# A change to a kernel

A Trainium2 kernel in Tile. Each change is traced through the code before it is run; then its result is given, and at the end why.

## The inputs

From the reference program:

~~~python
D_MODEL = 1024
BATCH = 1
SEQ = 1024
DEPTH = 2
CHUNK = 64
RW_HEAD_DIM = 64
RW_WIDTH = D_MODEL // 2
RW_HEADS = RW_WIDTH // RW_HEAD_DIM
DECAY_LORA = 64
AAA_LORA = 64
AT_HEAD_DIM = 64
AT_WIDTH = D_MODEL // 2
AT_HEADS = AT_WIDTH // AT_HEAD_DIM
LEFT_CHUNKS = 8
BAND_CHUNKS = LEFT_CHUNKS + 1
REL_CLIP = 2 * CHUNK
SG_CHUNK = 128
SG_WIDTH = D_MODEL
SG_GROUPS = 8
SG_GROUP_DIM = SG_WIDTH // SG_GROUPS
SHIFT_WIDTH = 3 * RW_WIDTH + DECAY_LORA + AAA_LORA
EVEN_IN = SHIFT_WIDTH + RW_WIDTH + 4 * AT_WIDTH
EVEN_MIX = RW_WIDTH + AT_WIDTH
ODD_IN = 3 * SG_WIDTH
RMS_EPS = 1e-6
LN_EPS = 1e-5
GN_EPS = 64e-5
NEG_INF = -1e30
kernel_name = "hybrid_rwkv7_chunkattn_gmlp_encoder"
_first_inputs = setup_inputs
_narrow_inputs = setup_inputs
~~~

The reference program's inputs, by name, type and shape:

~~~text
x: float32 [1, 1024, 1024]
norm_g: float32 [2, 1024]
w_in_e: float32 [1, 1024, 4224]
shift_mu: float32 [1, 1664]
rw_w0: float32 [1, 512]
rw_w2: float32 [1, 64, 512]
rw_a0: float32 [1, 512]
rw_a2: float32 [1, 64, 512]
rw_kk: float32 [1, 512]
rw_ka: float32 [1, 512]
rw_rk: float32 [1, 8, 64]
rw_lnx_g: float32 [1, 512]
rw_lnx_b: float32 [1, 512]
att_bias: float32 [1, 8, 257]
w_out_e: float32 [1, 1024, 1024]
w_in_o: float32 [1, 1024, 3072]
sg_ln_g: float32 [1, 1024]
sg_ln_b: float32 [1, 1024]
sg_w: float32 [1, 8, 128, 128]
sg_b: float32 [1, 8, 128]
w_out_o: float32 [1, 1024, 1024]
final_g: float32 [1024]
~~~

## The kernel

This version passes the check below. Parts that the changes do not touch are left out, as marked.

~~~python
from contextlib import ExitStack
import concourse.bass as bass
import concourse.tile as tile
from concourse import bass_utils, mybir
from concourse.masks import make_identity
from concourse._compat import with_exitstack
F32 = mybir.dt.float32
F32R = mybir.dt.float32r
I32 = mybir.dt.int32
BF16 = mybir.dt.bfloat16
AF = mybir.ActivationFunctionType
ALU = mybir.AluOpType
AX = mybir.AxisListType
PSUM = bass.MemoryType.PSUM
DRAM = bass.MemoryType.DRAM
P = 128
T = 1024
D = 1024
KO = 8
NPAIR = 4
C = 64
NPRE = 2
LEAD = 3
NEARLY = 3
FILLS = [6] * 8
QB = [96, 0, 0, 0]
QC = [[10, 10, 10]] * 4
W0SCALE = 0.6065306597126334
def f32(ap):
    return ap.bitcast(F32)
def rsqrt_small(nc, pool, out, v, tag):
    shp = list(v.shape)
    t = pool.tile(shp, F32, tag=tag, name="rsq_t")
    nc.vector.tensor_single_scalar(out.bitcast(I32), v.bitcast(I32), 1, op=ALU.arith_shift_right)
    nc.vector.tensor_scalar(out.bitcast(I32), out.bitcast(I32), -1, 0x5F3759DF, op0=ALU.mult, op1=ALU.add)
    if shp[1] == 1:
        h = pool.tile(shp, F32, tag=tag + "h", name="rsq_h")
        nc.vector.tensor_single_scalar(h, v, -0.5, op=ALU.mult)
    for _ in range(3):
        if shp[1] == 1:
            nc.vector.scalar_tensor_tensor(t, out, h, out, op0=ALU.mult, op1=ALU.mult)
        else:
            nc.vector.tensor_mul(t, out, out)
            nc.vector.scalar_tensor_tensor(t, t, -0.5, v, op0=ALU.mult, op1=ALU.mult)
        nc.vector.scalar_tensor_tensor(out, t, 1.5, out, op0=ALU.add, op1=ALU.mult)
@with_exitstack
def trunk_kernel(
    ctx, tc, x, norm_g, w_in_e, shift_mu, rw_w0, rw_w2, rw_a0, rw_a2, rw_kk, rw_ka, rw_rk,
    rw_lnx_g, rw_lnx_b, att_bias, w_out_e, w_in_o, sg_ln_g, sg_ln_b, sg_w, sg_b,
    w_out_o, final_g, out, dbg=None,
):
    nc = tc.nc
    x = x[0]
    out = out[0]
    cp = ctx.enter_context(tc.tile_pool(name="const", bufs=1))
    dr = ctx.enter_context(tc.tile_pool(name="dram", bufs=1, space=DRAM))
    xp = ctx.enter_context(tc.tile_pool(name="xn", bufs=1, side="right"))
    fl = ctx.enter_context(tc.tile_pool(name="fl", bufs=1, side="right"))
    ident = cp.tile([P, P], F32, name="ident")
    make_identity(nc, ident)
    gmask = cp.tile([P, P], F32, name="gmask")
    nc.vector.memset(gmask, 1.0)
    for r in range(2):
        for q in range(2):
            blk = gmask[64 * r:64 * r + 64, 64 * q:64 * q + 64]
            nc.gpsimd.affine_select(
                out=blk, in_=blk, compare_op=ALU.is_ge, fill=0.0,
                base=-1 if q == 0 else 0, pattern=[[1, 64]], channel_multiplier=-1)
    rows = [
        (norm_g.rearrange("a (r c) -> (a r) c", c=P), 16),
        (shift_mu.rearrange("a (r c) -> (a r) c", c=P), 13),
        (rw_w0.rearrange("a (r c) -> (a r) c", c=P), 4),
        (rw_a0.rearrange("a (r c) -> (a r) c", c=P), 4),
        (rw_kk.rearrange("a (r c) -> (a r) c", c=P), 4),
        (rw_ka.rearrange("a (r c) -> (a r) c", c=P), 4),
        (rw_rk.rearrange("a (r h) c -> (a r) (h c)", h=2), 4),
        (rw_lnx_g.rearrange("a (r c) -> (a r) c", c=P), 4),
        (rw_lnx_b.rearrange("a (r c) -> (a r) c", c=P), 4),
        (sg_ln_g.rearrange("a (r c) -> (a r) c", c=P), 8),
# ... lines 80 to 82 left out
    ca = pi.enter_context(tc.tile_pool(name="ca", bufs=1))
    p0_ = ExitStack()
    p0 = p0_.enter_context(tc.tile_pool(name="p0", bufs=1))
    prow = ca.tile([P, P], F32, name="prow")
    nc.vector.memset(prow, 0.0)
    bones = ca.tile([P, P], F32, name="bones")
# ... lines 89 to 91 left out
    smask = ca.tile([P, 8, 64], F32, name="smask")
# ... lines 93 to 99 left out
    def load_params():
        for (ap, n), o in zip(rows, offs):
            nc.sync.dma_start(prow[o:o + n, :], ap)
        nc.sync.dma_start(w2a2[0:64, :], rw_w2[0])
        nc.sync.dma_start(w2a2[64:128, :], rw_a2[0])
    par = cp.tile([P, nrow], F32, name="par")
    O_G, O_MU, O_W0, O_A0, O_KK, O_KA, O_RK, O_LG, O_LB, O_SG = offs
    def col(off, j):
        return par[:, off + j:off + j + 1]
    w2a2 = ca.tile([P, 512], F32, name="w2a2")
    omm = cp.tile([P, 13], F32, name="omm")
    hw0 = cp.tile([P, 4], F32, name="hw0")
    ha0 = cp.tile([P, 4], F32, name="ha0")
    hka = cp.tile([P, 4], F32, name="hka")
    oka = cp.tile([P, 4], F32, name="oka")
    hlg = cp.tile([P, 4], F32, name="hlg")
    hlb = cp.tile([P, 4], F32, name="hlb")
    rkb = ca.tile([P, 4, P], F32, name="rkb")
    def derive():
        nc.vector.tensor_scalar(omm, par[:, O_MU:O_MU + 13], -1.0, 1.0, op0=ALU.mult, op1=ALU.add)
        for dst, off in ((hw0, O_W0), (ha0, O_A0), (hka, O_KA), (hlg, O_LG), (hlb, O_LB)):
            nc.vector.tensor_single_scalar(dst, par[:, off:off + 4], 0.5, op=ALU.mult)
        nc.vector.tensor_scalar(oka, par[:, O_KA:O_KA + 4], -0.5, 1.0, op0=ALU.mult, op1=ALU.add)
        for p in range(4):
            nc.vector.tensor_scalar(rkb[:, p, :], bones, col(O_RK, p), 0.5, op0=ALU.mult, op1=ALU.mult)
    def dtile(name, shape):
        return dr.tile(shape, F32, name=name)
# ... lines 127 to 139 left out
    def load_w(wp, src, c0, n=P):
        wh = wp.tile([P, KO, n], F32R, tag="wh", name="wh", bufs=2)
        wl = wp.tile([P, KO, n], F32R, tag="wl", name="wl", bufs=2)
        src = src[:, c0:c0 + n].rearrange("(k p) c -> p k c", p=P)
        for i in range(2):
            ks = slice(4 * i, 4 * i + 4)
            raw = wp.tile([P, 4, n], F32, tag="wraw", name="wraw", bufs=2)
            nc.sync.dma_start(raw, src[:, ks])
            nc.scalar.copy(wh[:, ks], raw)
            nc.gpsimd.tensor_tensor(wl[:, ks], raw, f32(wh[:, ks]), op=ALU.subtract)
        return wh, wl
    def run(steps):
        for _ in steps:
            pass
    class Fill:
        def __init__(self):
            self.steps, self.mark, self.fresh = None, None, False
            self.order = mybir.DependencyInfo(mybir.DependencyClass.NoSync, mybir.DependencyReason.SCHED_ONLY)
        def pump(self, n, mark):
            self.mark, self.fresh = mark, True
            for _ in range(n):
                next(self.steps, None)
            self.mark = None
        def __call__(self, inst, start):
            if self.mark is not None and (self.fresh or start):
                tc.add_manual_dep(inst.ins, self.mark.ins.name, self.order, reason="issue order")
                self.fresh = False
    fill = Fill()
    def mm3_steps(ps, ah, al, bh, bl, nk=KO):
        for k in range(nk):
            fill(nc.tensor.matmul(ps, lhsT=ah(k), rhs=bh(k), start=(k == 0), stop=False), k == 0)
            yield
            fill(nc.tensor.matmul(ps, lhsT=ah(k), rhs=bl(k), start=False, stop=False), False)
            yield
            fill(nc.tensor.matmul(ps, lhsT=al(k), rhs=bh(k), start=False, stop=(k == nk - 1)), False)
            if k < nk - 1:
                yield
    def mm3(*args):
        run(mm3_steps(*args))
    xH = xp.tile([P, KO, T], F32R, tag="xH", name="xH")
    xL = xp.tile([P, KO, T], F32R, tag="xL", name="xL")
    pw = ExitStack()
    wp = pw.enter_context(tc.tile_pool(name="wts", bufs=2, side="right"))
    pa = ExitStack()
    ps_acc = pa.enter_context(tc.tile_pool(name="ps_acc", bufs=2, space=PSUM))
    pr = ExitStack()
    ps_m = pr.enter_context(tc.tile_pool(name="ps_m", bufs=2, space=PSUM))
    ps_zy = pr.enter_context(tc.tile_pool(name="ps_zy", bufs=1, space=PSUM))
    ps_u = pr.enter_context(tc.tile_pool(name="ps_u", bufs=1, space=PSUM))
    ps_s = pr.enter_context(tc.tile_pool(name="ps_s", bufs=1, space=PSUM))
    ps_x = pr.enter_context(tc.tile_pool(name="ps_x", bufs=1, space=PSUM))
    def rms_scale(pool, xt, dg):
        ssq = pool.tile([P, 1], F32, tag="ssq", name="ssq", bufs=3)
        rstd = pool.tile([P, 1], F32, tag="rstd", name="rstd", bufs=3)
        junk = pool.tile([P, D], BF16, tag="junk", name="junk", bufs=2)
        nc.scalar.activation(junk, xt, AF.Square, accum_out=ssq)
        nc.vector.tensor_scalar(ssq, ssq, 1.0 / D, 1e-6, op0=ALU.mult, op1=ALU.add)
        rsqrt_small(nc, pool, rstd, ssq, "rsq0")
        nc.vector.tensor_scalar_mul(dg, ident, rstd)
    def norm_t(pool, psp, tag, xts, goff, xH, xL, hf):
        dgs = []
        for i in range(4):
            dg = pool.tile([P, P], F32, tag="ndg", name="ndg", bufs=5)
# ... lines 203 to 205 left out
        for c in range(KO):
            pst = psp.tile([P, 4, P], F32, tag=tag, name="pst")
# ... lines 208 to 213 left out
    xt0 = [p0.tile([P, D], F32, tag="xt", name="xt", bufs=8) for _ in range(8)]
# ... lines 215 to 220 left out
    psp = ps_zy.tile([P, P], F32, tag="zy", name="psp")
# ... lines 222 to 227 left out
    def proj_cm(*args, **kw):
        run(proj_steps(*args, **kw))
    def proj_steps(src, c0, evac, w=None, step=512):
        wh, wl = w or load_w(wp, src, c0)
        for hf in range(2):
            ps = ps_acc.tile([P, 512], F32, tag="acc", name="acc")
            for o in range(0, 512, step):
                sl = slice(hf * 512 + o, hf * 512 + o + step)
                yield from mm3_steps(ps[:, o:o + step], lambda k: wh[:, k, :], lambda k: wl[:, k, :],
                                     lambda k: xH[:, k, sl], lambda k: xL[:, k, sl])
                if o + step < 512:
                    yield
            evac(ps, hf)
            yield
    pcs = cp.tile([P, 16, 4], F32, name="pcs")
    Sst = [cp.tile([P, 4, P], F32, name=f"S{i}") for i in range(2)]
    for i in range(2):
        nc.gpsimd.memset(Sst[i], 0.0)
    ra = pi.enter_context(tc.tile_pool(name="ra", bufs=2, reuse_waits="tile"))
    def shifted(dsts, j):
        prev = [None]
        def evac(ps, hf):
            tm = ra.tile([P, 513], F32, tag="tm", name="tm", bufs=2)
            nc.scalar.activation(tm[:, 1:513], ps, AF.Copy, scale=col(O_MU, j))
            if hf == 0:
                nc.gpsimd.memset(tm[:, 0:1], 0.0)
            else:
                nc.gpsimd.tensor_copy(tm[:, 0:1], prev[0][:, 512:513])
            prev[0] = tm
            nc.vector.scalar_tensor_tensor(
                dsts[hf], ps, omm[:, j:j + 1], tm[:, 0:512], op0=ALU.mult, op1=ALU.add)
        return evac
    def gate_evac(dst):
        def evac(ps, hf):
            th = fl.tile([P, 512], F32, tag="gt", name="th", bufs=3)
            nc.scalar.activation(th, ps, AF.Tanh, scale=0.5)
            gt = fl.tile([P, 512], F32, tag="gt", name="gt", bufs=3)
            nc.vector.scalar_tensor_tensor(gt, th, 1.0, ps, op0=ALU.add, op1=ALU.mult)
            nc.sync.dma_start(dst[:, hf * 512:hf * 512 + 512], gt)
        return evac
    wad = ra.tile([P, T], F32, tag="wad", name="wad", bufs=1)
    sh_wad = shifted([wad[:, 0:512], wad[:, 512:1024]], 12)
    def lora_evac(ps, hf):
        sh_wad(ps, hf)
        sl = slice(hf * 512, hf * 512 + 512)
        nc.scalar.activation(wad[0:64, sl], wad[0:64, sl], AF.Tanh)
    proj_cm(w_in_e[0], 1536, lora_evac, w_lora)
    BIG = 1e30
    sk = dr.tile([8, P, 512], F32, name="sk")
    rows_d = dr.tile([6, T], F32, name="rows_d")
    bQ_d = [dr.tile([P, 256], F32, name=f"bQ_d{h}") for h in range(8)]
    bT_d = [dr.tile([P, 256], F32, name=f"bT_d{h}") for h in range(8)]
    bTap = lambda h: bass.AP(sk.tensor, sk.offset + 128 + h * P * 512, [[511, P], [1, 256]])
    def att_tables():
        ab = ra.tile([8, 257], F32, tag="tb", name="ab", bufs=3)
        nc.sync.dma_start(ab, att_bias[0])
        ext = ra.tile([8, 384], F32, tag="tb", name="ext", bufs=3)
# ... lines 285 to 287 left out
        for h in range(8):
            bt_ = ra.tile([P, 256], F32, tag="tb", name="bt_", bufs=3)
# ... lines 290 to 292 left out
            pt = ps_u.tile([P, 256], F32, tag="uy", name="pt")
            nc.tensor.transpose(pt[:, 128:256], bt_[:, 0:128], ident)
            nc.tensor.transpose(pt[:, 0:128], bt_[:, 128:256], ident)
            bq_ = ra.tile([P, 256], F32, tag="tb", name="bq_", bufs=3)
            nc.scalar.copy(bq_, pt)
            nc.sync.dma_start(bQ_d[h], bq_)
        for i, (val, lo, hi) in enumerate([(0.0, 0, 0), (0.0, 0, 0), (1.0, 64, 128), (1.0, 0, 128),
                                           (1.0, 0, 128), (BIG, 0, 64)]):
            xf = ra.tile([1, 512], F32, tag="tb", name="xf", bufs=3)
            xr = ra.tile([1, 512], F32R, tag="tb", name="xr", bufs=3)
# ... lines 303 to 309 left out
    for p in range(NPAIR):
        rT = [ra.tile([P, 512], F32, tag="rT", name="rT", bufs=4) for _ in range(2)]
        kT = [ra.tile([P, 512], F32, tag="kT", name="kT", bufs=4) for _ in range(2)]
        vT = [ra.tile([P, 512], F32, tag="vT", name="vT", bufs=4) for _ in range(2)]
# ... lines 314 to 316 left out
        rs = ra.tile([P, T], F32, tag="rs", name="rs", bufs=1)
        for hf in range(2):
            sq = ra.tile([P, 512], F32, tag="sq", name="sq", bufs=2)
            nc.scalar.activation(sq, kT[hf], AF.Square, scale=col(O_KK, p))
            psn = ps_m.tile([P, 512], F32, tag="m", name="psn")
# ... lines 322 to 325 left out
        for hf in range(2):
# ... lines 327 to 329 left out
            psw = ps_m.tile([P, 512], F32, tag="m", name="psw")
            nc.tensor.matmul(psw, lhsT=w2a2[0:64, psl], rhs=wad[0:64, tsl], start=True, stop=True)
            lw = ra.tile([P, 512], F32, tag="lw", name="lw", bufs=2)
            nc.scalar.activation(lw, psw, AF.Tanh, scale=0.5, bias=hw0[:, p:p + 1])
            nc.vector.tensor_scalar(lw, lw, -0.5 * W0SCALE, -0.5 * W0SCALE, op0=ALU.mult, op1=ALU.add)
            cs = ra.tile([P, 512], F32, tag="cs", name="cs", bufs=2)
            nc.vector.tensor_tensor_scan(
                cs, smask.rearrange("p a b -> p (a b)"), lw, 0.0, op0=ALU.mult, op1=ALU.add)
            e1 = ra.tile([P, 8, 65], F32, tag="e1", name="e1", bufs=2)
            nc.gpsimd.memset(e1[:, :, 0:1], 1.0)
            nc.scalar.activation(e1[:, :, 1:65], c3(cs), AF.Exp)
            em = ra.tile([P, 512], F32, tag="em", name="em", bufs=2)
            nc.scalar.activation(em, cs, AF.Exp, scale=-1.0)
            nc.gpsimd.tensor_copy(pcs[:, 8 * hf:8 * hf + 8, p], e1[:, :, 64])
            psa = ps_m.tile([P, 512], F32, tag="m", name="psa")
            nc.tensor.matmul(psa, lhsT=w2a2[64:128, psl], rhs=wad[64:128, tsl], start=True, stop=True)
            ta = ra.tile([P, 512], F32, tag="ta", name="ta", bufs=2)
            nc.scalar.activation(ta, psa, AF.Tanh, scale=0.5, bias=ha0[:, p:p + 1])
            km = ra.tile([P, 512], F32, tag="km", name="km", bufs=2)
            nc.vector.tensor_scalar(km, ta, hka[:, p:p + 1], oka[:, p:p + 1], op0=ALU.mult, op1=ALU.add)
            nc.vector.tensor_scalar(ta, ta, 0.5, 0.5, op0=ALU.mult, op1=ALU.add)
            nc.gpsimd.tensor_tensor(km, km, k, op=ALU.mult)
            kn = ra.tile([P, 512], F32, tag="kn", name="kn", bufs=2)
            nc.vector.scalar_tensor_tensor(kn, k, col(O_KK, p), rs[:, tsl], op0=ALU.mult, op1=ALU.mult)
            ar = ra.tile([P, 8, P], F32, tag="ar", name="ar", bufs=2)
            bk = ra.tile([P, 8, P], F32, tag="bk", name="bk", bufs=2)
# ... lines 356 to 364 left out
            psb = ps_m.tile([P, 512], F32, tag="m", name="psb")
            nc.tensor.matmul(psb, lhsT=rkb[:, p, :], rhs=km, start=True, stop=True)
            b_ = ra.tile([P, 512], F32, tag="bv", name="bv", bufs=2)
# ... lines 368 to 370 left out
            psv = ps_m.tile([P, 512], F32, tag="m", name="psv")
            for i in range(4):
                nc.tensor.transpose(psv[:, i * P:(i + 1) * P], v[:, i * P:(i + 1) * P], ident)
            vt = ra.tile([P, 4, P], F32, tag="vt", name="vt", bufs=2)
# ... lines 375 to 381 left out
    re_ = pe.enter_context(tc.tile_pool(name="re", bufs=1, reuse_waits="tile"))
    rb = p2.enter_context(tc.tile_pool(name="rb", bufs=1, side="right", reuse_waits="tile"))
    quart = [dict() for _ in range(4)]
    def stage_a(q):
        d = quart[q]
        hf = q // 2
        d["ar"], d["g"], d["bt"], d["uv"] = [], [], [], []
        rq = (re_, rb)[q % 2]
        for cg in range(2):
            o = 4 * (q % 2) + 2 * cg
            uv = rq.tile([P, 2, 4, P], F32, tag="uv", name="uv", bufs=2)
            ar = rq.tile([P, 4, 2, P], F32, tag="ar", name="ar", bufs=2)
            bk = re_.tile([P, 4, 2, P], F32, tag="bk", name="bk", bufs=1)
            for p in range(NPAIR):
                nc.sync.dma_start(bk[:, p], bk_d[p][hf][:, o:o + 2, :])
                nc.sync.dma_start(ar[:, p], ar_d[p][hf][:, o:o + 2, :])
            for p in range(NPAIR):
                nc.sync.dma_start(
                    uv[64:128, :, p, :], v_d[p][hf].rearrange("(c s) n -> s c n", s=64)[:, o:o + 2, :])
            g = rq.tile([P, 4, 2, 2, P], F32, tag="G", name="G", bufs=2)
            bt = rq.tile([P, 4, 2, P], F32, tag="bt", name="bt", bufs=2)
            for pj in range(2):
                psg = [ps_m.tile([P, 4, P], F32, tag="m", name=f"psg{h}") for h in range(2)]
                for j in range(2):
                    for i in range(2):
                        for h in range(2):
                            hs = slice(64 * h, 64 * h + 64)
                            nc.tensor.matmul(psg[h][:, 2 * j + i], lhsT=bk[hs, 2 * pj + j, i, :],
                                             rhs=ar[hs, 2 * pj + j, i, :], start=True, stop=True)
                for h in range(2):
                    nc.vector.tensor_tensor(
                        g[:, 2 * pj:2 * pj + 2, :, h, :].rearrange("p j i t -> p (j i) t"), psg[h],
                        gmask.unsqueeze(1).to_broadcast([P, 4, P]), op=ALU.mult)
            d["g"].append(g)
            c0 = 4 * q + 2 * cg
            for i in range(2):
                nc.gpsimd.tensor_tensor(
                    bk[:, :, i, :], bk[:, :, i, :], pcs[:, c0 + i, :].unsqueeze(2).to_broadcast([P, 4, P]), op=ALU.mult)
            for pj in range(2):
                pst = ps_m.tile([P, 4, P], F32, tag="m", name="pst")
                for j in range(2):
                    for i in range(2):
                        nc.tensor.transpose(pst[:, 2 * j + i], bk[:, 2 * pj + j, i, :], ident)
                nc.scalar.copy(bt[:, 2 * pj:2 * pj + 2].rearrange("p j i t -> p (j i) t"), pst)
                psk = ps_m.tile([64, 2, 2, P], F32, tag="m", name="psk")
                for i in range(2):
                    for j in range(2):
                        for h in range(2):
                            hs = slice(64 * h, 64 * h + 64)
                            nc.tensor.matmul(psk[:, i, j, hs], lhsT=g[64:128, 2 * pj + j, i, h, 0:64],
                                             rhs=uv[64:128, i, 2 * pj + j, hs], start=True, stop=True)
                nc.scalar.copy(uv[0:64, :, 2 * pj:2 * pj + 2, :], psk)
            d["ar"].append(ar)
            d["bt"].append(bt)
            d["uv"].append(uv)
    def stage_b(q):
        d = quart[q]
        nd = dr.tile([2, 32, 32, 32], F32, tag="nd", name="nd", bufs=2)
        nd2 = dr.tile([2, 32, 32, 32], F32, tag="nd2", name="nd2", bufs=2)
        gvs = [g.rearrange("p j c h t -> p (j c h) t") for g in d["g"]]
        for pg in range(2):
            for b in range(2):
                blk = slice(32 * b, 32 * b + 32)
                mark = nc.sync.dma_start(nd[b, 16 * pg:16 * pg + 16].rearrange("q s t -> s q t"), gvs[pg][blk, :, blk])
        nb = re_.tile([P, 32, 32], F32, tag="nb", name="nb", bufs=1)
        nc.sync.dma_start(
            nb.rearrange("p a b -> p (a b)"),
            nd.rearrange("b q s t -> (b q) (s t)").unsqueeze(0).to_broadcast([2, 64, 1024]))
        nq = re_.tile([P, 16, 32], F32, tag="nq", name="nq", bufs=1)
        for m in range(2):
            (nc.gpsimd.tensor_copy if m else nc.scalar.copy)(
                nq[64 * m:64 * m + 64, :, :], nb[64 * m:64 * m + 64, m::2, :])
        tmp = re_.tile([P, 128], F32, tag="nbt", name="nbt", bufs=1)
        for s in range(1, 31):
            n = 31 - s
            k = (s - 1) // 2 + 1
            tv = tmp[:, 0:k * n].rearrange("p (a b) -> p a b", b=n)
            nc.vector.tensor_tensor(
                tv, nq[:, 0:k, s:s + 1].to_broadcast([P, k, n]),
                nb[:, s:s + 1, s + 1:32].to_broadcast([P, k, n]), op=ALU.mult)
            nc.vector.tensor_tensor(nq[:, 0:k, s + 1:32], nq[:, 0:k, s + 1:32], tv, op=ALU.add)
        for m in range(2):
            nc.gpsimd.memset(nq[64 * m:64 * m + 64, :, :].rearrange("p a b -> p (a b)")[:, m::34], 1.0)
            nc.sync.dma_start(
                nd2.rearrange("b q (i m) t -> m (b q) i t", m=2)[m], nq[64 * m:64 * m + 64, :, :])
        for pg in range(2):
            for b in range(2):
                blk = slice(32 * b, 32 * b + 32)
                nc.sync.dma_start(gvs[pg][blk, :, blk], nd2[b, 16 * pg:16 * pg + 16].rearrange("q s t -> s q t"))
        for pg in range(2):
            gv = gvs[pg]
            nt = re_.tile([64, 16, 32], F32, tag="nt", name="nt", bufs=1)
            nc.vector.transpose(nt[32:64, :, :].rearrange("p a b -> p (a b)"), gv[0:32, :, 32:64])
            nc.vector.transpose(nt[0:32, :, :].rearrange("p a b -> p (a b)"), gv[0:32, :, 0:32])
            psx = ps_x.tile([32, 512], F32, tag="x", name="psx")
            for i in range(16):
                nc.tensor.matmul(psx[:, 32 * i:32 * i + 32], lhsT=nt[32:64, i, :], rhs=gv[32:64, i, 32:64],
                                 start=True, stop=True)
            xs = re_.tile([32, 512], F32, tag="xs", name="xs", bufs=1)
            nc.scalar.copy(xs, psx)
            psx2 = ps_x.tile([32, 512], F32, tag="x", name="psx2")
            for i in range(16):
                nc.tensor.matmul(psx2[:, 32 * i:32 * i + 32], lhsT=nt[0:32, i, :], rhs=xs[:, 32 * i:32 * i + 32],
                                 start=True, stop=True)
            nc.scalar.copy(gv[0:32, :, 32:64], psx2.rearrange("p (a b) -> p a b", b=32))
        return mark
    def stage_c(q):
        d = quart[q]
        yt = [rb.tile([P, 512], F32, tag="yt", name="yt", bufs=3) for _ in range(2)]
        d["yt"] = yt
        ph = [(p, h, slice(64 * h, 64 * h + 64)) for p in range(NPAIR) for h in range(2)]
        for c in range(4):
            cc = 4 * q + c
            ci = c % 2
            ar, g, bt, uv = (d[n][c // 2] for n in ("ar", "g", "bt", "uv"))
            S, Sn = Sst[cc % 2], Sst[(cc + 1) % 2]
            nc.gpsimd.tensor_tensor(Sn, S, pcs[:, cc, :].unsqueeze(2).to_broadcast([P, 4, P]), op=ALU.mult)
            zy = ps_zy.tile([P, 4, P], F32, tag="zy", name="zy")
            for p in range(NPAIR):
                mark = nc.tensor.matmul(zy[:, p, :], lhsT=ar[:, p, ci, :], rhs=S[:, p, :],
                                        start=True, stop=True)
            fill.pump(QC[q][0], mark)
            z = rb.tile([64, 4, P], F32, tag="z", name="z", bufs=1)
            nc.vector.tensor_tensor(z, zy[0:64], uv[0:64, ci], op=ALU.add)
            yr = yt[c // 2][64 * (c % 2):64 * (c % 2) + 64, :]
            nc.scalar.copy(yr, zy[64:128].rearrange("p a b -> p (a b)"))
            uy = ps_u.tile([P, 4, P], F32, tag="uy", name="uy")
            for p, h, hs in ph:
                mark = nc.tensor.matmul(uy[0:64, p, hs], lhsT=g[0:64, p, ci, h, 0:64],
                                        rhs=z[:, p, hs], start=True, stop=True)
            fill.pump(QC[q][1], mark)
            nc.scalar.copy(uv[0:64, ci], uy[0:64])
            ss = ps_s.tile([P, 4, 64], F32, tag="ss", name="ss")
            for p, h, hs in ph:
                mark = nc.tensor.matmul(ss[hs, p, :], lhsT=bt[:, p, ci, hs], rhs=uv[:, ci, p, hs],
                                        start=True, stop=True)
            fill.pump(QC[q][2], mark)
            for h in range(2):
                hs = slice(64 * h, 64 * h + 64)
                nc.vector.tensor_tensor(Sn[hs, :, hs], ss[hs], Sn[hs, :, hs], op=ALU.add)
            for p, h, hs in ph:
                nc.tensor.matmul(uy[64:128, p, hs], lhsT=g[:, p, ci, h, 64:128],
                                 rhs=uv[:, ci, p, hs], start=True, stop=True)
            nc.vector.tensor_tensor(yr, uy[64:128].rearrange("p a b -> p (a b)"), yr, op=ALU.add)
    def stage_d(q):
        for a in range(2):
            yt = quart[q]["yt"][a]
            y3 = yt.rearrange("p (h n) -> p h n", n=64)
            st = rb.tile([P, 8], F32, tag="st", name="st", bufs=2)
            nc.vector.reduce_sum(st, y3, axis=AX.X)
            nc.vector.tensor_single_scalar(st, st, 1.0 / 64, op=ALU.mult)
            cen = rb.tile([P, 8, 64], F32, tag="cen", name="cen", bufs=2)
            nc.gpsimd.tensor_tensor(cen, y3, st.unsqueeze(2).to_broadcast([P, 8, 64]), op=ALU.subtract)
            sq = rb.tile([P, 8, 64], F32, tag="cen", name="sq", bufs=2)
            nc.scalar.activation(sq, cen, AF.Square)
            vr = rb.tile([P, 8], F32, tag="vr", name="vr", bufs=2)
            nc.vector.reduce_sum(vr, sq, axis=AX.X)
            nc.vector.tensor_scalar(vr, vr, 1.0 / 64, 64e-5, op0=ALU.mult, op1=ALU.add)
            rg = rb.tile([P, 8], F32, tag="rg", name="rg", bufs=2)
            rsqrt_small(nc, rb, rg, vr, "rsq1")
# ... lines 542 to 545 left out
            psy = ps_x.tile([P, 4, P], F32, tag="x", name="psy")
            for p in range(NPAIR):
                nc.tensor.transpose(psy[:, p], c4[:, p], ident)
            bv = rb.tile([P, 4, P], F32, tag="bv", name="bv", bufs=1)
            ga = rb.tile([P, 4, P], F32, tag="ga", name="ga", bufs=1)
            nc.sync.dma_start(bv, bv_d[:, :, tok].rearrange("a p t -> p a t"))
            nc.sync.dma_start(ga, ga_d[:, :, tok].rearrange("a p t -> p a t"))
            nc.vector.tensor_tensor(c4, psy, hlg.unsqueeze(2).to_broadcast([P, 4, P]), op=ALU.mult)
            nc.gpsimd.tensor_tensor(c4, c4, bv, op=ALU.add)
            nc.gpsimd.tensor_tensor(c4, c4, ga, op=ALU.mult)
            nc.sync.dma_start(ya_d[:, :, tok].rearrange("a p t -> p a t"), c4)
            if dbg is not None and "ya" in dbg:
                nc.sync.dma_start(dbg["ya"][:, tok].rearrange("(a p) t -> p a t", p=P), c4)
    def split_evac(dst, scale):
        def evac(ps, hf):
            sl = slice(hf * 512, hf * 512 + 512)
            h_ = fl.tile([P, 512], F32R, tag="gt", name="sh", bufs=3)
            l_ = fl.tile([P, 512], F32R, tag="gt", name="sl", bufs=3)
            nc.scalar.activation(h_, ps, AF.Copy, scale=scale)
            nc.vector.scalar_tensor_tensor(l_, ps, scale, f32(h_), op0=ALU.mult, op1=ALU.subtract)
            nc.sync.dma_start(dst[0][:, sl], f32(h_))
            nc.sync.dma_start(dst[1][:, sl], f32(l_))
        return evac
    def vb_evac(p):
        def evac(ps, hf):
            vs = fl.tile([P, 512], F32, tag="gt", name="vs", bufs=3)
            nc.scalar.activation(vs, ps, AF.Copy, scale=0.5)
            pv = ps_acc.tile([P, 4, P], F32, tag="acc", name="pv")
            for i in range(4):
                nc.tensor.transpose(pv[:, i], vs[:, i * P:(i + 1) * P], ident)
            vh = fl.tile([P, 4, P], F32R, tag="gt", name="vh", bufs=3)
            vl = fl.tile([P, 4, P], F32R, tag="gt", name="vl", bufs=3)
            nc.scalar.copy(vh, pv)
            nc.vector.tensor_tensor(vl, pv, f32(vh), op=ALU.subtract)
            for i, v_ in enumerate((vh, vl)):
                for h in range(2):
                    nc.sync.dma_start(
                        vb_d[2 * p + h][hf * 512:hf * 512 + 512, i].rearrange("(a t) d -> t a d", t=P),
                        f32(v_)[:, :, 64 * h:64 * h + 64])
        return evac
    def att_steps(p, step=512):
        for c0, evac, in ((2176, split_evac([q_d[0][p], q_d[1][p]], -0.125)),
                          (2688, split_evac([k_d[0][p], k_d[1][p]], 1.0)),
                          (3200, vb_evac(p)), (3712, gate_evac(gb_d[p]))):
            yield from proj_steps(w_in_e[0], c0 + p * P, evac, step=step)
    def early_steps():
        for p in range(NEARLY):
            yield from att_steps(p)
    fill.steps = early_steps()
    for p in range(NPAIR):
        proj_cm(w_in_e[0], 1664 + p * P, gate_evac(ga_d[p]), step=256)
    stage_a(0)
    fill.pump(QB[0], stage_b(0))
    stage_a(1)
    for q in range(3):
        stage_c(q)
        if q < 2:
            stage_a(q + 2)
        fill.pump(QB[q + 1], stage_b(q + 1))
        stage_d(q)
    pe.close()
    pb = ExitStack()
    al = pb.enter_context(tc.tile_pool(name="al", bufs=1, reuse_waits="tile"))
    heads = [dict() for _ in range(8)]
    def att_load(h):
        d = heads[h]
        p, hs = h // 2, slice(64 * (h % 2), 64 * (h % 2) + 64)
        ap_, nb_ = (al, 2) if h % 3 < 2 else (at, 1)
        bQ = al.tile([P, 256], F32, tag="bQ", name="bQ", bufs=2)
        bT = al.tile([P, 256], F32, tag="bT", name="bT", bufs=3)
        T1q = ap_.tile([67, T], F32R, tag="T1q", name="T1q", bufs=nb_)
        T2q = ap_.tile([P, T], F32R, tag="T2q", name="T2q", bufs=nb_)
        T1k = ap_.tile([67, T], F32R, tag="T1k", name="T1k", bufs=nb_)
        T2k = ap_.tile([P, T], F32R, tag="T2k", name="T2k", bufs=nb_)
        nc.sync.dma_start(f32(T1q[0:64, :]), q_d[0][p][hs, :])
        nc.sync.dma_start(f32(T1k[0:64, :]), k_d[0][p][hs, :])
        nc.sync.dma_start(f32(T2q[64:128, :]), q_d[0][p][hs, :])
        nc.sync.dma_start(f32(T2q[0:64, :]), q_d[1][p][hs, :])
        nc.sync.dma_start(f32(T2k[0:64, :]), k_d[0][p][hs, :])
        nc.sync.dma_start(f32(T2k[64:128, :]), k_d[1][p][hs, :])
        nc.sync.dma_start(f32(T1q[64:67, :]), rows_d[0:3, :])
        nc.sync.dma_start(f32(T1k[64:67, :]), rows_d[3:6, :])
        nc.sync.dma_start(bQ, bQ_d[h])
        nc.sync.dma_start(bT, bT_d[h])
        mr = al.tile([P, 2, 8], F32, tag="mr", name="mr", bufs=2)
        sm = al.tile([P, 2, 8], F32, tag="sm", name="sm", bufs=2)
        fm = al.tile([P, 8], F32, tag="fm", name="fm", bufs=2)
        junks = [al.tile([P, 384], BF16, tag="junk", name="junk", bufs=2) for _ in range(1)]
        vb = al.tile([P, 8, P], F32R, tag="vb", name="vb", bufs=2)
        nc.sync.dma_start(f32(vb), vb_d[h].rearrange("(a t) x d -> t a (x d)", t=P))
        d.update(T1q=T1q, T2q=T2q, T1k=T1k, T2k=T2k, vb=vb, bT=bT, bQ=bQ, mr=mr, sm=sm, fm=fm, junks=junks)
    for h in range(2):
        att_load(h)
    stage_c(3)
    stage_d(3)
    p2.close()
    pr.close()
    run(fill.steps)
    if dbg is not None and "stop" in dbg:
        return
    at = pb.enter_context(tc.tile_pool(name="at", bufs=1, reuse_waits="tile"))
    pq = ExitStack()
    ps_t = pq.enter_context(tc.tile_pool(name="ps_t", bufs=5, space=PSUM, reuse_waits="tile"))
    ps_po = pq.enter_context(tc.tile_pool(name="ps_po", bufs=1, space=PSUM, reuse_waits="tile"))
    def att_a(h):
        d = heads[h]
        if h > 1:
            att_load(h)
        p, hs = h // 2, slice(64 * (h % 2), 64 * (h % 2) + 64)
        T1q, T2q, T1k, T2k, vb, bQ, mr, sm, fm, junks = (
            d[n] for n in ("T1q", "T2q", "T1k", "T2k", "vb", "bQ", "mr", "sm", "fm", "junks"))
        junks = list(junks)
        nc.gpsimd.memset(sm, 0.0)
        for j in range(8):
            qs = slice(j * P, j * P + P)
            f0 = max(0, j - 4)
            nf = max(0, j - 1 - f0)
            init = 3.0e38
            if nf:
                sf = ps_t.tile([P, 384], F32, tag="s", name="sf")
                a = 0
                if j >= 4:
                    nc.tensor.matmul(sf[:, 0:P], lhsT=T1q[0:67, qs], rhs=T1k[0:67, f0 * P:f0 * P + P],
                                     start=True, stop=False)
                    nc.tensor.matmul(sf[:, 0:P], lhsT=T2q[:, qs], rhs=T2k[:, f0 * P:f0 * P + P],
                                     start=False, stop=True)
                    a = 1
                if nf > a:
                    ks = slice((f0 + a) * P, (f0 + nf) * P)
                    nc.tensor.matmul(sf[:, a * P:nf * P], lhsT=T1q[0:64, qs], rhs=T1k[0:64, ks],
                                     start=True, stop=False)
                    nc.tensor.matmul(sf[:, a * P:nf * P], lhsT=T2q[:, qs], rhs=T2k[:, ks],
                                     start=False, stop=True)
                init = fm[:, j:j + 1]
                nc.vector.tensor_reduce(init, sf[:, 0:nf * P], axis=AX.X, op=ALU.min)
            n0 = max(0, j - 1)
            nw = (j + 1 - n0) * P
            ks = slice(n0 * P, (j + 1) * P)
            sn = ps_t.tile([P, 256], F32, tag="s", name="sn")
            nc.tensor.matmul(sn[:, 0:nw], lhsT=T1q[0:64, qs], rhs=T1k[0:64, ks], start=True, stop=False)
            nc.tensor.matmul(sn[:, 0:nw], lhsT=T2q[:, qs], rhs=T2k[:, ks], start=False, stop=True)
            mj = mr[:, 0, j:j + 1]
            nc.vector.tensor_tensor_reduce(
                sn[:, 0:nw], sn[:, 0:nw], bQ[:, 256 - nw:256], 1.0, init,
                op0=ALU.add, op1=ALU.min, accum_out=mj)
            junk = junks.pop() if junks else at.tile([P, 384], BF16, tag="junk", name="junk", bufs=2)
            nc.scalar.activation(junk[:, 0:nw], sn[:, 0:nw], AF.Exp, bias=mj, scale=-1.0,
                                 accum_out=sm[:, 0, j:j + 1])
            if nf:
                nc.scalar.activation(junk[:, 0:nf * P], sf[:, 0:nf * P], AF.Exp, bias=mj, scale=-1.0,
                                     accum_out=sm[:, 1, j:j + 1])
            yield
        nc.vector.tensor_tensor(sm[:, 0], sm[:, 0], sm[:, 1], op=ALU.add)
        nc.vector.reciprocal(mr[:, 1], sm[:, 0])
        pt = ps_t.tile([16, P], F32, tag="s", name="ptm")
        nc.tensor.transpose(pt, mr.rearrange("p a b -> p (a b)"), ident)
        mh = at.tile([8, 2, P], F32R, tag="mh", name="mh", bufs=2)
        nc.scalar.activation(mh[:, 0, :], pt[0:8], AF.Copy, scale=-1.0)
        nc.vector.scalar_tensor_tensor(mh[:, 1, :], pt[0:8], -1.0, f32(mh[:, 0, :]), op0=ALU.mult, op1=ALU.subtract)
        rr = at.tile([16, P], F32, tag="rr", name="rr", bufs=2)
        nc.scalar.copy(rr, pt)
        md = dr.tile([2, 8, P], F32, tag="md", name="md", bufs=2)
        nc.sync.dma_start(md.rearrange("x q c -> q x c"), f32(mh))
        nc.sync.dma_start(f32(T1q[64:66, :]), md.rearrange("x j c -> x (j c)"))
        rd = dr.tile([8, P], F32, tag="rd", name="rd", bufs=3)
# ... lines 711 to 713 left out
    def att_b(h):
# ... lines 715 to 717 left out
        if hh == 0:
            d["yb"] = [at.tile([P, 512], F32, tag="yb", name="yb", bufs=3) for _ in range(2)]
        for half_ in range(2):
# ... lines 721 to 723 left out
            if hh == 1:
                gb = at.tile([P, 512], F32, tag="gb", name="gb", bufs=2)
                nc.sync.dma_start(gb, gb_d[p][:, tok])
                rc = at.tile([P, 512], F32, tag="rc", name="rc", bufs=2)
# ... lines 728 to 732 left out
            po = ps_po.tile([P, 512], F32, tag="po", name="po")
            groups = [[0], [1, 3], [2]] if half_ == 0 else [[4], [3], [2, 0], [1, 6], [5, 7]]
            for n, grp in enumerate(groups):
                st = ps_t.tile([P, 512], F32, tag="s", name="st")
                pf = at.tile([P, 512], F32, tag="pf", name="pf", bufs=2)
                ph = at.tile([P, 512], F32R, tag="ph", name="ph", bufs=3)
                pl = at.tile([P, 512], F32R, tag="pl", name="pl", bufs=2)
                o, near, outs = 0, [], []
                for kb in grp:
# ... lines 742 to 756 left out
                    if nn:
                        b0 = (lo - kb) * P
                        nc.vector.tensor_tensor(st[:, o:o + nn], st[:, o:o + nn], bT[:, b0:b0 + nn], op=ALU.add)
                    outs.append((kb, slice(o, o + w), slice((lo - q0) * P, (lo - q0) * P + w)))
                    o += w
                nc.scalar.activation(pf[:, 0:o], st[:, 0:o], AF.Exp, scale=-1.0)
                nc.vector.tensor_copy(ph[:, 0:o], pf[:, 0:o])
                nc.gpsimd.tensor_tensor(pl[:, 0:o], pf[:, 0:o], f32(ph[:, 0:o]), op=ALU.subtract)
                for i, (kb, is_, os_) in enumerate(outs):
                    nc.tensor.matmul(po[:, os_], lhsT=vb[:, kb], rhs=ph[:, is_], start=(n == 0), stop=False)
                for i, (kb, is_, os_) in enumerate(outs):
                    last = nc.tensor.matmul(po[:, os_], lhsT=vb[:, kb], rhs=pl[:, is_], start=False,
                                            stop=(n == len(groups) - 1 and i == len(outs) - 1))
                yield last
            lo_ = at.tile([64, 512], F32, tag="lo", name="lo", bufs=1)
            nc.scalar.copy(lo_, po[64:128, :])
            nc.vector.tensor_tensor(yb[64 * hh:64 * hh + 64, :], po[0:64, :], lo_, op=ALU.add)
            if hh == 1:
                nc.gpsimd.tensor_tensor(yb, yb, gb, op=ALU.mult)
                nc.sync.dma_start(yb_d[p][:, tok], yb)
                if dbg is not None and "yb" in dbg:
                    nc.sync.dma_start(dbg["yb"][p * P:(p + 1) * P, tok], yb)
    def place_wout(*pools):
        return ([t_[:, k] for t_ in pools[0::2] for k in range(t_.shape[1])],
                [t_[:, k] for t_ in pools[1::2] for k in range(t_.shape[1])])
    def load_wout(pool, src, k):
        raw = pool.tile([P, D], F32, tag="wraw", name="wraw", bufs=2)
        nc.sync.dma_start(raw, src[k * P:(k + 1) * P, :])
        nc.scalar.copy(WH[k], raw)
        (nc.vector if k % 2 else nc.gpsimd).tensor_tensor(WL[k], raw, f32(WH[k]), op=ALU.subtract)
    def out_steps(t, ps_o, src, k0, nk, resid, ht, hp):
        tok = slice(t * P, t * P + P)
        raw = op.tile([P, nk, P], F32, tag="yraw", name="yraw", bufs=2)
        nc.sync.dma_start(raw, src[:, :, tok].rearrange("k p c -> p k c"))
        yh = op.tile([P, nk, P], F32R, tag="yh", name="yh", bufs=2)
        yl = op.tile([P, nk, P], F32R, tag="yl", name="yl", bufs=2)
        nc.scalar.copy(yh, raw)
        nc.vector.tensor_tensor(yl, raw, f32(yh), op=ALU.subtract)
        for n in range(2):
            ns = slice(512 * n, 512 * n + 512)
            xt = hp.tile([P, 512], F32, tag="res", name="res", bufs=2)
            nc.sync.dma_start(xt, resid(t)[:, ns])
            ps = ps_o.tile([P, 512], F32, tag="acc", name="acc")
            yield from mm3_steps(ps, lambda k: yh[:, k, :], lambda k: yl[:, k, :],
                                 lambda k: WH[k0 + k][:, ns], lambda k: WL[k0 + k][:, ns], nk)
            ht[n] = xt if ht[n] is None else ht[n]
            nc.vector.tensor_tensor(ht[n], ps, xt, op=ALU.add)
            yield
    def out_proj(*args):
        run(out_steps(*args))
    po_ = ExitStack()
    def fill_steps():
        nonlocal WH, WL, op
        for p in range(NEARLY, NPAIR):
            yield from att_steps(p)
        pw.close()
        WH, WL = place_wout(xp.tile([P, KO, D], F32R, tag="xH", name="WH"),
                            xp.tile([P, KO, D], F32R, tag="xL", name="WL"))
        op = po_.enter_context(tc.tile_pool(name="op", bufs=1, side="right"))
        for c in range(4):
            load_wout(op, w_out_e[0], c)
        for t in range(8):
            ht = [None, None]
            yield from out_steps(t, ps_acc, ya_d, 0, 4, lambda t: x[t * P:(t + 1) * P, :], ht, op)
            for n in range(2):
                nc.sync.dma_start(hp_d[t][:, 512 * n:512 * n + 512], ht[n])
            if t < 4:
                load_wout(op, w_out_e[0], 4 + t)
    WH = WL = op = None
    fill.steps = fill_steps()
    def weave(b, a, lead, n):
        for _ in range(lead):
            next(a, None)
        for inst in b:
            fill.pump(n, inst)
            next(a, None)
        run(a)
    run(att_a(0))
    for h in range(8):
        weave(att_b(h), att_a(h + 1) if h < 7 else iter(()), LEAD, FILLS[h])
    run(fill.steps)
    pq.close()
    pb.close()
    if dbg is not None and "stop2" in dbg:
        return
    pc_ = ExitStack()
    xp2 = pc_.enter_context(tc.tile_pool(name="xn2", bufs=1, reuse_waits="tile"))
    xH2 = xp2.tile([P, KO, T], F32R, name="xH2")
    xL2 = xp2.tile([P, KO, T], F32R, name="xL2")
    with tc.tile_pool(name="oh", bufs=1, reuse_waits="tile") as oh, \
            tc.tile_pool(name="ps_ot", bufs=2, space=PSUM) as ps_ot:
        hts = []
        for t in range(8):
            ht = oh.tile([P, D], F32, tag="ht", name="ht", bufs=6)
            out_proj(t, ps_acc, yb_d, 4, 4, lambda t: hp_d[t], [ht[:, 0:512], ht[:, 512:1024]], oh)
            nc.sync.dma_start(h_d[t], ht)
            hts.append(ht)
            if t % 4 == 3:
                norm_t(oh, ps_ot, "m", hts[t - 3:], O_G + 8, xH2, xL2, t // 4)
    po_.close()
    pa.close()
    y2_d = dr.tile([KO, P, T], F32, name="y2_d")
    pl_ = ExitStack()
    lp = ctx.enter_context(tc.tile_pool(name="lp", bufs=1, side="right"))
    pv_ = ExitStack()
    wp = pv_.enter_context(tc.tile_pool(name="wts3", bufs=2, side="right"))
    ps_acc = pl_.enter_context(tc.tile_pool(name="ps_acc1", bufs=4, space=PSUM))
    ps_m = pl_.enter_context(tc.tile_pool(name="ps_m1", bufs=2, space=PSUM))
    v8t = xp.tile([P, 8, D], F32, tag="xH", name="v8t")
    misc = xp.tile([P, 6, 8, P], F32R, tag="xL", name="misc")
    wTh, wTl = misc[:, 4], misc[:, 5]
    Rb = lp.tile([P, 8, P], F32, name="Rb")
    hsg = cp.tile([P, 8], F32, name="hsg")
    v3 = v8t.rearrange("p t (g c) -> p t g c", c=P)
    sw, lb2, rr2, rs1, wT = v3[:, 0], v3[0:2, 1], v3[0:2, 2], v3[0:1, 3], v3[:, 4]
    nc.sync.dma_start(sw, sg_w[0].rearrange("g i j -> i g j"))
    for g2 in range(2):
        pst = ps_m.tile([P, 512], F32, tag="m", name="pst")
        for i in range(4):
            nc.tensor.transpose(pst[:, i * P:(i + 1) * P], sw[:, 4 * g2 + i, :], ident)
        nc.scalar.copy(wT[:, 4 * g2:4 * g2 + 4, :].rearrange("p a b -> p (a b)"), pst)
# ... lines 878 to 883 left out
    ones = lp.tile([P, 1], F32, name="ones")
    nc.vector.memset(ones, 1.0)
    for g2 in range(2):
        psr = ps_m.tile([1, 512], F32, tag="m", name="psr")
# ... lines 888 to 891 left out
    for g2 in range(2):
        psR = ps_m.tile([P, 4, P], F32, tag="m", name="psR")
# ... lines 894 to 899 left out
    sv = lp.tile([P, 4, 8], F32, name="sv")
    for c2 in range(2):
        ws = [load_w(wp, w_in_o[0], 1024 + 256 * cb, n=256) for cb in (2 * c2, 2 * c2 + 1)]
        for t4 in range(2):
            for i in range(2):
                cb = 2 * c2 + i
                wh, wl = ws[i]
                for t in range(4 * t4, 4 * t4 + 4):
                    ts_ = slice(t * P, t * P + P)
                    ps = ps_acc.tile([P, 256], F32, tag="acc", name="accv")
# ... lines 910 to 914 left out
    wo = ctx.enter_context(tc.tile_pool(name="wo", bufs=1, side="right", reuse_waits="tile"))
    pu_ = ExitStack()
    wp = pu_.enter_context(tc.tile_pool(name="wts4", bufs=2, side="right", reuse_waits="tile"))
    Wpre = [wo.tile([P, NPRE, D], F32R, name=n) for n in ("WHp", "WLp")]
    mu = lp.tile([P, 8], F32, name="mu")
    nc.vector.tensor_tensor(mu, sv[:, 0, :], sv[:, 1, :], op=ALU.add)
    nc.vector.tensor_tensor(mu, mu, sv[:, 2, :], op=ALU.add)
    nc.vector.tensor_tensor(mu, mu, sv[:, 3, :], op=ALU.add)
    nc.vector.tensor_single_scalar(mu, mu, -1.0 / D, op=ALU.mult)
    va = lp.tile([P, 8], F32, name="va")
    for t in range(8):
        junk = lp.tile([P, D], mybir.dt.bfloat16, tag="junk", name="junk", bufs=1)
        nc.scalar.activation(junk, v8[t], AF.Square, bias=mu[:, t:t + 1], accum_out=va[:, t:t + 1])
    nc.vector.tensor_scalar(va, va, 1.0 / D, 1e-5, op0=ALU.mult, op1=ALU.add)
    vr = lp.tile([P, 8], F32, name="vr")
    rsqrt_small(nc, lp, vr, va, "rsq2")
    for t in range(8):
        nc.vector.tensor_scalar(v8[t], v8[t], mu[:, t:t + 1], vr[:, t:t + 1], op0=ALU.add, op1=ALU.mult)
    for g in range(8):
        wu = load_w(wp, w_in_o[0], 128 * g)
# ... lines 935 to 939 left out
        for hf in range(2):
            sl = slice(hf * 512, hf * 512 + 512)
            pu = ps_acc.tile([P, 512], F32, tag="acc", name="accu")
            mm3(pu, lambda k: wu[0][:, k], lambda k: wu[1][:, k],
                lambda k: xH2[:, k, sl], lambda k: xL2[:, k, sl])
            y = lp.tile([P, 512], F32, tag="y", name="y", bufs=2)
            nc.scalar.activation(y, pu, AF.Gelu_apprx_tanh)
            pg = ps_acc.tile([P, 512], F32, tag="acc", name="accg")
            mm3(pg, lambda k: wg[0][:, k], lambda k: wg[1][:, k],
                lambda k: xH2[:, k, sl], lambda k: xL2[:, k, sl])
            th = lp.tile([P, 512], F32, tag="th", name="th", bufs=2)
            nc.scalar.activation(th, pg, AF.Tanh, scale=0.5)
            nc.vector.scalar_tensor_tensor(th, th, 1.0, pg, op0=ALU.add, op1=ALU.mult)
            nc.gpsimd.tensor_tensor(y, y, th, op=ALU.mult)
            psv = ps_m.tile([P, 4, P], F32, tag="m", name="psv")
# ... lines 955 to 959 left out
            s_ = lp.tile([P, 4, P], F32, tag="s_", name="s_", bufs=2)
            nc.vector.scalar_tensor_tensor(
                s_, psv, hsg[:, g:g + 1], Rb[:, g:g + 1, :].to_broadcast([P, 4, P]), op0=ALU.mult, op1=ALU.add)
            nc.vector.tensor_tensor(y, y, s_.rearrange("p a b -> p (a b)"), op=ALU.mult)
            nc.sync.dma_start(y2_d[g][:, sl], y)
        if g == 4:
            WH, WL = place_wout(*Wpre)
# ... lines 967 to 971 left out
    WH, WL = place_wout(*Wpre, xp.tile([P, KO, D], F32R, tag="xH", name="WH")[:, 0:KO - NPRE],
                        xp.tile([P, KO, D], F32R, tag="xL", name="WL")[:, 0:KO - NPRE])
    with tc.tile_pool(name="op1", bufs=1) as op, \
            tc.tile_pool(name="ps_o1", bufs=6, space=PSUM) as ps_o:
        fg = op.tile([P, D], F32, name="fg")
# ... lines 977 to 979 left out
        for t in range(8):
            ht = op.tile([P, D], F32, tag="ht", name="ht", bufs=4)
            out_proj(t, ps_o, y2_d, 0, 8, lambda t: h_d[t], [ht[:, 0:512], ht[:, 512:1024]], op)
            ssq = op.tile([P, 1], F32, tag="ssq", name="ssq", bufs=2)
            junk = op.tile([P, D], BF16, tag="junk", name="junk", bufs=2)
            nc.scalar.activation(junk, ht, AF.Square, accum_out=ssq)
            nc.vector.tensor_scalar(ssq, ssq, 1.0 / D, 1e-6, op0=ALU.mult, op1=ALU.add)
            rstd = op.tile([P, 1], F32, tag="rstd", name="rstd", bufs=2)
            rsqrt_small(nc, op, rstd, ssq, "rsq3")
            nc.vector.scalar_tensor_tensor(ht, ht, rstd, fg, op0=ALU.mult, op1=ALU.mult)
            nc.sync.dma_start(out[t * P:(t + 1) * P, :], ht)
_INS = ['x', 'norm_g', 'w_in_e', 'shift_mu', 'rw_w0', 'rw_w2', 'rw_a0', 'rw_a2', 'rw_kk', 'rw_ka', 'rw_rk',
        'rw_lnx_g', 'rw_lnx_b', 'att_bias', 'w_out_e', 'w_in_o', 'sg_ln_g', 'sg_ln_b', 'sg_w', 'sg_b', 'w_out_o', 'final_g']
_OUTS = [((1, 1024, 1024), 'float32')]
def kernel(**inputs):
# ... lines 995 to 1001 left out
    for name in _INS:
# ... lines 1003 to 1006 left out
        args.append(nc.dram_tensor(f"in_{name}_dram", a.shape, _mybir.dt.from_np(a.dtype), kind="ExternalInput").ap())
    for i, (shape, dtype) in enumerate(_OUTS):
        dt = _mybir.dt.from_np(_np.dtype(dtype))
        args.append(nc.dram_tensor(f"out_{i}_dram", shape, dt, kind="ExternalOutput").ap())
# ... lines 1011 to 1016 left out
~~~

## The check

Each version is built for the chip and then run in the instruction-level simulator with its race detector on. The run must end, and the outputs must be finite and agree with the reference within bounds. A version can fail by a data race, a semaphore race, a deadlock, NaN or inf, wrong values, a read of memory that it has not written, or a refusal by the build. The simulator fills memory that was never written with NaN and refuses most reads of bytes that still belong to an earlier tile. Tile gives a tile its slot at its first write; tiles of one tag take their slots in the order in which the code first writes them, while other ready work may be reordered; a deadlock over slots is found when the kernel is built.

## Change 1, to the kernel above

~~~diff
--- before.py
+++ after.py
@@ -20,11 +20,11 @@
 NPAIR = 4
 C = 64
 NPRE = 2
-LEAD = 3
-NEARLY = 3
-FILLS = [6] * 8
+LEAD = 4
+NEARLY = 2
+FILLS = [9]*4+[7]*4
 QB = [96, 0, 0, 0]
-QC = [[10, 10, 10]] * 4
+QC = [[6,6,6]]*4
 W0SCALE = 0.6065306597126334
 def f32(ap):
     return ap.bitcast(F32)
@@ -595,8 +595,9 @@
     for p in range(NPAIR):
         proj_cm(w_in_e[0], 1664 + p * P, gate_evac(ga_d[p]), step=256)
     stage_a(0)
-    fill.pump(QB[0], stage_b(0))
+    mark = stage_b(0)
     stage_a(1)
+    fill.pump(QB[0], mark)
     for q in range(3):
         stage_c(q)
         if q < 2:
@@ -649,6 +650,8 @@
     ps_po = pq.enter_context(tc.tile_pool(name="ps_po", bufs=1, space=PSUM, reuse_waits="tile"))
     def att_a(h):
         d = heads[h]
+        while h // 2 not in ready:
+            fill.pump(1, None)
         if h > 1:
             att_load(h)
         p, hs = h // 2, slice(64 * (h % 2), 64 * (h % 2) + 64)
@@ -809,6 +812,7 @@
         nonlocal WH, WL, op
         for p in range(NEARLY, NPAIR):
             yield from att_steps(p)
+            ready.add(p)
         pw.close()
         WH, WL = place_wout(xp.tile([P, KO, D], F32R, tag="xH", name="WH"),
                             xp.tile([P, KO, D], F32R, tag="xL", name="WL"))
@@ -822,6 +826,7 @@
                 nc.sync.dma_start(hp_d[t][:, 512 * n:512 * n + 512], ht[n])
             if t < 4:
                 load_wout(op, w_out_e[0], 4 + t)
+    ready = set(range(NEARLY))
     WH = WL = op = None
     fill.steps = fill_steps()
     def weave(b, a, lead, n):
~~~

### Trace

**Step 1. The diff, hunk by hunk.**
- H1, constants: `LEAD` 3→4, `NEARLY` 3→2, `FILLS` 6×8→[9,9,9,9,7,7,7,7], `QC` 10→6. These move projection steps in trace order: tags `acc` (`ps_acc`), `wh`/`wl`/`wraw` (`wts`), `gt` (`fl`), DRAM `q_d`, `k_d`, `vb_d`, `gb_d`, `hp_d`.
- H2: the pump of `QB[0]` = 96 steps moves after `stage_a(1)`; the mark is still the last `nd` DMA of `stage_b(0)`.
- H3: `att_a(h)` pumps one step at a time until `h // 2 in ready`.
- H4: `ready.add(p)` after `att_steps(p)` in `fill_steps`.
- H5: `ready = set(range(NEARLY))` = {0, 1}.

**Step 2. Steps per pair.** `mm3_steps` with nk = 8 yields twice per k, plus once for k < 7: 23 yields. `proj_steps` with step = 512 adds one yield after `evac`: 24 per half, 48 per projection. Four projections give 192 per pair.

**Step 3. Early phase.** Before: 576 steps in `early_steps`, pumped 96 + 4·4·30 = 576, an exact match that confirms step 2. After: 2·192 = 384 steps, pumped 96 + 4·4·18 = 384, exact again.

Do heads 0 and 1 load pair 0 after it is written? `for h in range(2): att_load(h)` stands after `stage_c(0..2)`, so 96 + 3·72 = 312 steps are traced, more than 192. `q_d[*][0]`, `k_d[*][0]` and `vb_d[0..1]` are all written. Pair 1 ends with the last pump of `stage_c(3)`, ahead of `att_load(2)`.

**Step 4. Name `ready`.** `att_a` is a generator, so its body first runs at `run(att_a(0))`, after H5. `ready.add` mutates without rebinding, so no `nonlocal` is needed. `pump(1, None)` sets `self.mark = None`, and `__call__` then adds no edge. The loop ends because `fill_steps` adds 2 and 3.

**Step 5. Pumps per weave.** `groups` has 3 entries for half 0 and 5 for half 1, with `yield last` once per group: 8 pumps per head. Old totals: 48 per weave, so 192 after weave 3, and `att_load(6)` came at the start of weave 5. New totals: 72 per weave for h = 0..3 and 56 for h = 4..7. Lines 715-717 and 742-756 of `att_b` are left out.

**Step 6. Weaves by hand.** `att_a(h+1)` starts at the first lead `next` of weave h.
- Weave 0: `att_a(1)`, pair 0 ready; count 72.
- Weave 1: `att_a(2)`, pair 1 ready; 144.
- Weave 2: `att_a(3)`; 216. Pair 2 ends at step 192, and `ready.add(2)` runs in step 193.
- Weave 3: `att_a(4)` finds 2 in `ready`; 288.
- Weave 4: `att_a(5)`; 344.
- Weave 5: `att_a(6)` needs 3. Step 384 is the yield after the last `gb_d[3]` evac, and step 385 runs `ready.add(3)`. The loop pumps 41 steps, then `att_load(6)` is traced after every write of `q_d[*][3]`, `k_d[*][3]` and `vb_d[6..7]`. Count 385 + 56 = 441.
- Weave 6: 497. Weave 7: 553.

Without H3, `att_load(6)` at count 344 would read `vb_d[6]` with only 152 steps of pair 3 traced and `gb_d[3]` still open; the loop removes the dependence on that count. `gb_d[2]` is read in `att_b(5)` and `gb_d[3]` in `att_b(7)`, both after their pairs end.

**Step 7. Step 385 itself.** It also runs `pw.close()`, creates `WH`/`WL` on tags `xH`/`xL`, opens `op` on the right, traces `load_wout` c = 0..3 and the first matmul of `out_steps(0)`.
- Are pools closed in stack order? On the right, `rb` closed at `p2.close()`, so `wts` is on top when it closes. `al` and `at` are left pools, and `ps_t` and `ps_po` are PSUM pools.
- Is old `xH` still read? Its last reader is the final matmul of `gb_d[3]`, traced before step 385. The `bufs=1` slot passes to `WH` once those reads end, and they wait on no attention work that needs `WH`.

**Step 8. Output projection.** `out_steps` with nk = 4 has 11 + 1 yields per n, 24 per t, 192 in all: steps 385..576. By the end of weave 7, 553 are traced, and `run(fill.steps)` traces the other 23 before `pq.close()`. `ya_d` is complete since `stage_d(3)`. `hp_d[t]` is first read, and `WH[4..7]` first read by a matmul, in the `oh` block, after that run.

**Step 9. Slot cycles.** Can a pump cut at a new point leave a `gt` or `acc` slot waiting on untraced or dependent work?
- An `evac` holds no yield, so its tiles are traced whole. In `vb_evac` the three `gt` tiles `vs`, `vh` and `vl` fit `bufs=3`. `ps` and `pv` fill both `acc` slots, and `ps` is freed by the `vs` copy.
- In the attention phase only the fill stream takes `acc` and `gt` tiles, one after another.
- An open accumulation (`start=(k == 0)`) keeps its own `acc` tile. The interleaved `ps_t`/`ps_po` matmuls write other tiles, so other banks, and their `start=True` clears no bits of the open group. The Trainium skill, PSUM page, limits that clearing to the bank of the output.
- The manual edges point to `mark`, which is always traced before the pumped matmul, so they follow trace order and form no cycle among themselves.

**Step 10. H2.** The pumped matmuls now follow `stage_a(1)` in trace order and depend on a DMA of `stage_b(0)`, which needs only `g` of quarter 0. `stage_a(1)` uses `ps_m`, `re_` and `rb`; the pump uses `wts`, `ps_acc` and `fl`. No tag is shared, and `stage_a(1)` reads nothing the pump writes.

**Step 11. `LEAD` = 4.** `att_a` has 8 yields in its loop and a tail, so it needs 9 `next` calls. With lead 4 the tail is traced after group 5 of `att_b(h)`; with lead 3 it was after group 6.
- Tag `s` (`bufs=5`): each j takes `sf` and `sn`, both last read inside that step. `st` is last read by the `Exp` of its group, and `ptm` by `mh` and `rr`. No tile of tag `s` spans a yield, so in any interleaving here the last read of each is traced before the next step's tiles of that tag.
- `rd`: the tail of h+1 writes it while only `rd` of h and h−1 can be live in `att_b(h)`. That makes three tiles.
- `T1q` slots: `att_load(h+1)` sits at the first `next`, unmoved by `LEAD`, with h and h+1 live beside a finished h−1.
- Lines 711-713 and 728-732 are left out.

**Step 12. Space.** No tile, shape or `bufs` changes. PSUM holds `ps_acc` 2 + `ps_t` 5 + `ps_po` 1 = 8 banks. `wts` lives two weaves longer next to `al` and `at`, a set already live together through weave 3 of the old code, and `op` opens only after `wts` closes.

**Step 13. Weighing.** No step ends in a fault. The riskiest new access is `att_load(6)` reading `q_d[*][3]`, `k_d[*][3]` and `vb_d[6]`. It is closed by `while h // 2 not in ready`, together with `ready.add(p)` standing after `yield from att_steps(p)`. What remains is a scheduling or space effect of opening `op` inside weave 5. The version is expected to pass.

Verdict before the run: it passes the check (chance of passing: 87 in 100).

### Result

The version passed the check.

## Why change 1 passed

A near version produced NaN or inf:

~~~text
NonfiniteError: kh_d3_145 has 65536 nan elements, 100%
~~~

From that version to this one:

~~~diff
--- before.py
+++ after.py
@@ -21,9 +21,9 @@
 C = 64
 NPRE = 2
-LEAD = 3
+LEAD = 4
 NEARLY = 2
-FILLS = [6] * 8
+FILLS = [9]*4+[7]*4
 QB = [96, 0, 0, 0]
-QC = [[10, 10, 10]] * 4
+QC = [[6,6,6]]*4
 W0SCALE = 0.6065306597126334
 def f32(ap):
@@ -596,6 +596,7 @@
         proj_cm(w_in_e[0], 1664 + p * P, gate_evac(ga_d[p]), step=256)
     stage_a(0)
-    fill.pump(QB[0], stage_b(0))
+    mark = stage_b(0)
     stage_a(1)
+    fill.pump(QB[0], mark)
     for q in range(3):
         stage_c(q)
@@ -650,4 +651,6 @@
     def att_a(h):
         d = heads[h]
+        while h // 2 not in ready:
+            fill.pump(1, None)
         if h > 1:
             att_load(h)
@@ -810,4 +813,5 @@
         for p in range(NEARLY, NPAIR):
             yield from att_steps(p)
+            ready.add(p)
         pw.close()
         WH, WL = place_wout(xp.tile([P, KO, D], F32R, tag="xH", name="WH"),
@@ -823,4 +827,5 @@
             if t < 4:
                 load_wout(op, w_out_e[0], 4 + t)
+    ready = set(range(NEARLY))
     WH = WL = op = None
     fill.steps = fill_steps()
~~~

The weak place is the move of pair 2 from `early_steps` into `fill_steps` by `NEARLY = 2`. Tile orders accesses by trace order, so a load traced before the store of the same DRAM tile reads unwritten bytes, which the simulator fills with NaN. Each pair takes 192 pumped steps, and each weave pumps 8·`FILLS[h]`.

In the near version `FILLS = [6] * 8` gives 48 per weave. `att_load(4)` opens weave 3 at count 144, and pair 2 is enough by then for its q, k and vb stores. `att_load(6)` opens weave 5 at count 240, only 48 steps into pair 3, so its k stores are not traced. The message names `kh_d3_145`, 100% NaN. The definition of `k_d` is left out, but the name and the 65536 = 64·1024 elements match `k_d[0][p][hs, :]` for p = 3, the first load of `att_load(6)` whose store is not yet traced.

Here the rates alone give 344 at that point. The k stores are covered, but `gb_d[3]` is unfinished. `while h // 2 not in ready:` with `ready.add(p)` after `yield from att_steps(p)` has step 385 pumped before `att_load(6)`, whatever `FILLS` holds. The rule comes from the code. With `NEARLY = 3`, pair 3 ended at count 192, before that load.

On a chip. No chip run of this version is shown, and a pass in the simulator leaves that open.

The trace in hindsight. The forecast was right. Step 6 decided it: the loop on `ready` stands before `att_load(6)`, and its counts (344, 385, 441, 553) recount correctly. At least two details are false, and neither of the two affects the verdict. Step 12 says `wts` lives two weaves longer, but `pw.close()` moves from step 193 at the first pump of weave 4 to step 385 at the start of weave 5, about one weave. Step 11 says each j takes `sf`, but j = 0 and j = 1 have `nf` = 0 and take only `sn`. Step 6 notes 152 steps of pair 3 at count 344; the `vb_d[6]` stores are traced by step 144, so the new `FILLS` alone would cover that load (not run), and the loop is the general guard. Step 11 rested on left-out lines for the `rd` reads. The pass settles the doubts over opening `op` inside weave 5, slot cycles and space, for the build and the simulator.

To carry over. When producer work is moved into a generator that is pumped by counts, count the steps traced before each consumer's first load of the DRAM tile, and check that a count or a guard puts the store ahead of it in trace order.
